# A change to a kernel

A Trainium2 kernel in Tile. Each change is traced through the code before it is run; then its result is given, and at the end why.

## The inputs

From the reference program:

~~~python
D_MODEL = 1024
BATCH = 1
SEQ = 512
DEPTH = 2
MEM_LEN = 256
ROPE_THETA = 10000.0
EPS = 1e-6
Q_BLOCK = 128
MAX_POS_OFFSET = 4096
DIFF_HEADS = 8
DIFF_HEAD_DIM = 64
DIFF_V_DIM = 2 * DIFF_HEAD_DIM
DIFF_QK_W = DIFF_HEADS * 2 * DIFF_HEAD_DIM
DIFF_V_W = DIFF_HEADS * DIFF_V_DIM
MLA_HEADS = 8
MLA_Q_LORA = 384
MLA_KV_LORA = 256
MLA_NOPE_DIM = 64
MLA_ROPE_DIM = 32
MLA_V_DIM = 64
MLA_QK_DIM = MLA_NOPE_DIM + MLA_ROPE_DIM
MLA_V_W = MLA_HEADS * MLA_V_DIM
CROSS_HEADS = 4
CROSS_HEAD_DIM = 128
CROSS_W = CROSS_HEADS * CROSS_HEAD_DIM
N_BRANCHES = 3
D_FF = 4 * D_MODEL
IN_SIZES = (DIFF_QK_W, DIFF_QK_W, DIFF_V_W, MLA_Q_LORA, MLA_KV_LORA + MLA_ROPE_DIM, CROSS_W, N_BRANCHES * D_MODEL)
IN_WIDTH = sum(IN_SIZES)
kernel_name = "hybrid_diffattn_mla_memxattn_sqrelu"
~~~

The reference program's inputs, by name, type and shape:

~~~text
x: float32 [1, 512, 1024]
mem: float32 [1, 256, 1024]
positions: int32 [1, 512]
g_mix: float32 [2, 1024]
w_in: float32 [2, 1024, 7328]
b_gate: float32 [2, 3072]
diff_q_gain: float32 [2, 64]
diff_k_gain: float32 [2, 64]
diff_lambda: float32 [2, 4, 64]
diff_out_gain: float32 [2, 128]
w_diff_o: float32 [2, 1024, 1024]
mla_qa_gain: float32 [2, 384]
w_mla_qb: float32 [2, 384, 768]
mla_kva_gain: float32 [2, 256]
w_mla_kvb: float32 [2, 256, 1024]
mla_q_gain: float32 [2, 96]
mla_k_gain: float32 [2, 96]
w_mla_o: float32 [2, 512, 1024]
mem_gain: float32 [2, 1024]
w_mem_kv: float32 [2, 1024, 1024]
cross_q_gain: float32 [2, 128]
cross_k_gain: float32 [2, 128]
w_cross_o: float32 [2, 512, 1024]
w_out: float32 [2, 1024, 1024]
g_mlp: float32 [2, 1024]
w_mlp1: float32 [2, 1024, 4096]
w_mlp2: float32 [2, 4096, 1024]
~~~

## The kernel

This version passes the check below. Parts that the changes do not touch are left out, as marked.

~~~python
import math
from contextlib import ExitStack
import concourse.bass as bass
import concourse.tile as tile
from concourse import mybir
from concourse.masks import make_causal_mask, make_identity
from concourse._compat import with_exitstack
F32 = mybir.dt.float32
F32R = mybir.dt.float32r
AF = mybir.ActivationFunctionType
ALU = mybir.AluOpType
AX = mybir.AxisListType
P = 128
S = 512
NT = S // P
D = 1024
KT = D // P
L = 2
MEM = 256
EPS = 1e-6
NEG = -1.0e30
PLAN = ["gx:1 K0 gx:1 Q0 gx:1 K1 gx:1 Q1", "gx mem", "xq d0", "d1 ym", "gc:6", "d2 gc", "d3", "gd:5", "gd"]
C_MIX, C_MLP, C_MEM, C_B, C_QA, C_KVA, C_DO, C_MQ, C_MK, C_CQ, C_CK, C_N = 0, 8, 16, 24, 48, 51, 53, 54, 55, 56, 57, 58
INV_FREQ_BITS = [
    1065353216, 1061157137, 1058010522, 1054337179, 1050798235, 1047712804, 1043732615, 1040747895,
    1036831949, 1033475086, 1030116803, 1026341397, 1023510242, 1019364176, 1016180025, 1012562929,
    1008981770, 1005959600, 1001931932, 998911607, 995049015, 991652109, 988353832, 984533390,
    981668463, 977573004, 974350870, 970790694, 967166815, 964208660, 960132947, 957076594,
]
TWO_PI = [6.3125, -0.029296875, -1.9073486328125e-05, 1.2516975402832031e-06, 3.958120942115784e-09,
          1.0913936421275139e-11, -6.536993168992922e-13]
MAGIC = 12582912.0
class Entry:
    def __init__(self, fn, units=()):
        self.fn, self.units = fn, list(units)
def merge(att, gemm):
# ... lines 37 to 39 left out
    j = 0
    for i, a in enumerate(att):
        out.append(a)
        while j < m and j * n < (i + 1) * m:
# ... lines 44 to 48 left out
def tile_trunk(ctx: ExitStack, tc: tile.TileContext, x_t, mem_t, mem_n, pos, ifr, gcol, grow, w_ck, w_cq, w_kvb, w_qb,
               w_mem, w_xq, w_d, w_g, w_oc, w_om, w_od, w_out, w_1, w_2, out):
    nc = tc.nc
    V, A, G, T = nc.vector, nc.scalar, nc.gpsimd, nc.tensor
    def pool(name, bufs, **kw):
        return ctx.enter_context(tc.tile_pool(name=name, bufs=bufs, **kw))
    RB, NB = 3, 4
    cst = pool("cst", 1)
    sm = pool("sm", 2)
    pw_raw, pw_hi, pw_lo = pool("wraw", RB), pool("whi", NB), pool("wlo", NB)
    pools = {n: pool(n, b) for n, b in (("H", 16), ("O", 16), ("X", 8), ("G", 1), ("B", 24), ("scr", 5), ("PT", 4))}
    p_p = pool("P", 3)
    PS = {n: pool("ps_" + n, b, space=bass.MemoryType.PSUM) for n, b in (("acc", 2), ("s", 3), ("tp", 2), ("o", 1))}
    dram = pool("dram", 1, space=bass.MemoryType.DRAM)
    cnt = [0]
    def nm(s):
        cnt[0] += 1
        return f"{s}{cnt[0]}"
    def tl(which, dt=F32):
        return pools[which].tile([P, 512], dt, tag=which, name=nm(which))
    def ps(which):
        return PS[which].tile([P, 512], F32, tag="ps" + which, name=nm("ps" + which))
    def ct(name, shape, dt=F32):
        return cst.tile(shape, dt, tag=name, name=name)
    def small(tag, n, bufs=2):
        return sm.tile([P, n], F32, tag=tag, name=nm(tag), bufs=bufs)
    def copy_to(o, i):
        A.activation(out=o, in_=i, func=AF.Copy)
    def scale_to(o, i, col):
        A.activation(out=o, in_=i, func=AF.Copy, scale=col)
    def split_into(hi, lo, src):
        A.activation(out=hi, in_=src, func=AF.Copy)
        V.tensor_tensor(out=lo, in0=src, in1=hi, op=ALU.subtract)
    def split_scaled(hi, lo, src, col):
        A.activation(out=hi, in_=src, func=AF.Copy, scale=col)
        V.scalar_tensor_tensor(out=lo, in0=src, scalar=col, in1=hi, op0=ALU.mult, op1=ALU.subtract)
    def mm3(o, l, r, first, last, **kw):
        T.matmul(o, lhsT=l[0], rhs=r[0], start=first, stop=False, **kw)
        T.matmul(o, lhsT=l[0], rhs=r[1], start=False, stop=False, **kw)
        T.matmul(o, lhsT=l[1], rhs=r[0], start=False, stop=last, **kw)
    ident = ct("ident", [P, P])
    make_identity(nc, ident)
    mask = ct("mask", [P, P])
    make_causal_mask(nc, mask, mask_val=NEG)
    ones = ct("ones", [P, 1])
    G.memset(ones, 1.0)
    mhalf = ct("mhalf", [P, 16])
    G.memset(mhalf, -0.5)
    gc = ct("gc", [P, L, C_N])
    A.dma_start(out=gc, in_=gcol)
    posi = ct("posi", [P, NT], mybir.dt.int32)
    A.dma_start(out=posi, in_=pos)
    fr = ct("fr", [P, 32])
    A.dma_start(out=fr, in_=ifr.partition_broadcast(P))
    gr = ct("gr", [P, L, 128])
    A.dma_start(out=gr, in_=grow[:, 0:128].partition_broadcast(P))
    def rsq(o, e, n):
        G.tensor_tensor(out=o, in0=e, in1=mhalf[:, :n], op=ALU.pow)
    cosd, sind, nsind = ct("cosd", [P, NT, 32]), ct("sind", [P, NT, 32]), ct("nsind", [P, NT, 32])
    am, bm = ct("am", [P, NT, 32]), ct("bm", [P, NT, 32])
    hb = ct("hb", [P, L, 24])
    neglam = ct("neglam", [P, L])
    dgain = ct("dgain", [P, L])
    def trig():
        posf = small("posf", NT, 1)
        V.tensor_copy(out=posf, in_=posi)
        z = tl("B")
        r, k1, k2, t = (z[:, i * 128:(i + 1) * 128].rearrange("p (t f) -> p t f", t=NT) for i in range(4))
        V.tensor_tensor(out=r, in0=posf.unsqueeze(2).broadcast_to([P, NT, 32]), in1=fr.unsqueeze(1).broadcast_to([P, NT, 32]), op=ALU.mult)
        def rnd(o, i, inv, mul):
            V.tensor_scalar(o, i, inv, MAGIC, ALU.mult, ALU.add)
            V.tensor_scalar(o, o, MAGIC, mul, ALU.subtract, ALU.mult)
        def sub(k, c, o=r):
            V.scalar_tensor_tensor(out=o, in0=k, scalar=-c, in1=r, op0=ALU.mult, op1=ALU.add)
# ... lines 123 to 140 left out
        for i in range(4):
            sub(k2, q[i])
        V.tensor_scalar(r, r, 3.1415925, -3.1415925, ALU.min, ALU.max)
        A.activation(out=sind, in_=r, func=AF.Sin)
        A.activation(out=t, in_=r, func=AF.Sin, scale=0.5)
        V.tensor_tensor(out=t, in0=t, in1=t, op=ALU.mult)
        V.tensor_scalar(cosd, t, -2.0, 1.0, ALU.mult, ALU.add)
        V.tensor_scalar(nsind, sind, -1.0, None, ALU.mult)
        G.tensor_copy(out=am[:, :, 0:16], in_=cosd[:, :, ::2])
        G.tensor_copy(out=am[:, :, 16:32], in_=cosd[:, :, ::2])
        G.tensor_copy(out=bm[:, :, 0:16], in_=nsind[:, :, ::2])
        G.tensor_copy(out=bm[:, :, 16:32], in_=sind[:, :, ::2])
        lvt = tl("B")
        A.dma_start(out=lvt.rearrange("p (l d) -> p l d", l=L), in_=grow[:, 128:384].partition_broadcast(P))
# ... lines 155 to 166 left out
    def mem_stats():
        sq4 = small("mss4", 4, 1)
        for t in range(2):
            for j in range(2):
                mt, junk = tl("B"), tl("B")
                A.dma_start(out=mt, in_=mem_n[t * P:(t + 1) * P, j * 512:(j + 1) * 512])
                A.activation(out=junk, in_=mt, func=AF.Square, accum_out=sq4[:, 2 * t + j:2 * t + j + 1])
        ss = small("mss", 2, 1)
        V.tensor_reduce(out=ss, in_=sq4.rearrange("p (t j) -> p t j", t=2), axis=AX.X, op=ALU.add)
        ms = small("msm", 2, 1)
        V.tensor_scalar(ms, ss, 1.0 / D, EPS, ALU.mult, ALU.add)
        mst["r"] = small("rmem", 2, 1)
        rsq(mst["r"], ms, 2)
        mst["eps"] = small("epsm", 2, 1)
        V.tensor_scalar(mst["eps"], ms, EPS, None, ALU.mult)
    xs_dram = dram.tile([D, S], F32, name="xs_dram")
    st = {}
    def feed(l, k, xt, gbase, dst, sqs):
        hi, lo = tl(dst, F32R), tl(dst, F32R)
        split_scaled(hi, lo, xt, gc[:, l, gbase + k:gbase + k + 1])
# ... lines 187 to 193 left out
    def new_sqs():
        return tl("scr")
    def tok_sums(sqs):
        q = ps("tp")
        for t in range(NT):
            T.matmul(q[:, t:t + 1], lhsT=sqs[:, t * P:(t + 1) * P], rhs=ones, start=True, stop=True)
        return q
    def row_stats(sqs):
        q = tok_sums(sqs)
        ms = small("ms", 4)
        V.tensor_scalar(ms, q[:, :NT], 1.0 / D, EPS, ALU.mult, ALU.add)
        r = small("r", 4)
        rsq(r, ms, 4)
        q2 = ps("tp")
        for t in range(NT):
            T.matmul(q2[:, t * P:(t + 1) * P], lhsT=r[:, t:t + 1].broadcast_to([P, P]), rhs=ident, start=True, stop=True)
        R = sm.tile([P, 512], F32, tag="R", name=nm("R"), bufs=1)
        A.activation(out=R, in_=q2, func=AF.Copy)
        ex = small("epsx", 4)
        V.tensor_scalar(ex, ms, EPS, None, ALU.mult)
        return r, ex, R
    prog = []
    def tok(h, k, t):
        return h[k][0][:, t * P:(t + 1) * P], h[k][1][:, t * P:(t + 1) * P]
    def chunk256(units_of, h_of, ntok, done):
        state = {}
        def part(u):
            def fn(w):
                hh = h_of()
                if u == 0:
                    state["ps"] = [ps("acc") for _ in range(ntok // 2)]
                for tp in range(ntok // 2):
                    for kk in range(4):
                        k = 4 * u + kk
                        for ti in range(2):
                            o = state["ps"][tp][:, ti * 256:(ti + 1) * 256]
                            mm3(o, hh(k, 2 * tp + ti), (w[0][0][:, kk, :], w[0][1][:, kk, :]), k == 0 and ti == 0, k == KT - 1 and ti == 1)
                    if u == 1:
                        done(tp, state["ps"][tp])
            return fn
        return [Entry(part(u), [units_of[:, 4 * u:4 * u + 4, :]]) for u in range(2)]
    def layer(l):
        col = lambda c, n=P: gc[:n, l, c:c + 1]
        s = {}
        def build_rope():
            for qk in range(2):
                a = sm.tile([P, NT, 64], F32, tag=f"ra{qk}", name=nm("ra"), bufs=1)
                b = sm.tile([P, NT, 64], F32, tag=f"rb{qk}", name=nm("rb"), bufs=1)
                for half in range(2):
                    g = gr[:, l, qk * 64 + half * 32:qk * 64 + (half + 1) * 32].unsqueeze(1).broadcast_to([P, NT, 32])
                    G.tensor_tensor(out=a[:, :, half * 32:(half + 1) * 32], in0=cosd, in1=g, op=ALU.mult)
                    G.tensor_tensor(out=b[:, :, (1 - half) * 32:(2 - half) * 32], in0=(sind if half == 0 else nsind), in1=g, op=ALU.mult)
                s["rope", qk] = (a, b)
        def begin():
            if l == 0:
                sqs = new_sqs()
                h = []
                xts = []
                for k in range(KT):
                    xt = tl("X")
                    nc.sync.dma_start(out=xt, in_=x_t[k * P:(k + 1) * P, :])
                    xts.append(xt)
                    if k in (0, 2, 5):
                        load_raw()
                for k, xt in enumerate(xts):
                    h.append(feed(0, k, xt, C_MIX, "H", sqs))
                st["h"], st["sqs"] = h, sqs
            s["h"] = st["h"]
        def stats():
            s["r"], s["epsx"], s["R"] = row_stats(st["sqs"])
            if l == 0:
                trig()
            build_rope()
            ex = s["epsx"]
            s["ex64"], s["ex128"] = small("ex64", 4), small("ex128", 4)
            V.tensor_scalar(s["ex64"], ex, 64.0, None, ALU.mult)
            V.tensor_scalar(s["ex128"], ex, 128.0, None, ALU.mult)
        def mem_begin(w):
            mh = []
            for i in range(4):
# ... lines 274 to 276 left out
                for j in range(2):
                    sl = slice(j * 256, (j + 1) * 256)
                    split_scaled(hi[:, sl], lo[:, sl], raw[:, sl], col(C_MEM + 2 * i + j))
                mh.append((hi, lo))
            s["mh"] = mh
            s["mk"], s["mv"] = [], []
        def mem_h():
            def g(k, t):
                o = (k % 2) * 256 + t * P
                return s["mh"][k // 2][0][:, o:o + P], s["mh"][k // 2][1][:, o:o + P]
            return g
        def mem_chunk(c):
            def done(tp, q):
                if c < 2:
                    y = tl("scr")
                    A.activation(out=y, in_=q, func=AF.Copy)
                    z = tl("scr")
                    A.activation(out=z, in_=y, func=AF.Square)
                    ss = small("ss", 8, 4)
                    V.tensor_reduce(out=ss[:, :4], in_=z.rearrange("p (g d) -> p g d", d=128), axis=AX.X, op=ALU.add)
                    e = small("e", 8, 4)
                    V.scalar_tensor_tensor(out=e[:, :4].rearrange("p (t h) -> p t h", t=2), in0=ss[:, :4].rearrange("p (t h) -> p t h", t=2), scalar=1.0 / 128,
                                           in1=mst["eps"].unsqueeze(2).broadcast_to([P, 2, 2]), op0=ALU.mult, op1=ALU.add)
                    f = small("f", 8, 4)
                    rsq(f[:, :4], e[:, :4], 4)
                    yv = y.rearrange("p (g d) -> p g d", d=128)
                    V.tensor_tensor(out=yv, in0=yv, in1=f[:, :4].unsqueeze(2).broadcast_to([P, 4, 128]), op=ALU.mult)
                    tp_ = ps("tp")
                    for h in range(2):
                        for t in range(2):
                            T.transpose(tp_[:, h * 256 + t * P:h * 256 + (t + 1) * P], in_=yv[:, t * 2 + h, :], identity=ident)
                    o = tl("B")
                    scale_to(o, tp_, col(C_CK))
                    s["mk"].append(o)
                else:
                    hi, lo = tl("B", F32R), tl("B", F32R)
                    for t in range(2):
                        sl = slice(t * 256, (t + 1) * 256)
                        split_scaled(hi[:, sl], lo[:, sl], q[:, sl], mst["r"][:, t:t + 1])
                    s["mv"].append((hi, lo))
            return chunk256(w_mem[l, c], mem_h, 2, done)
        def x_h():
            return lambda k, t: tok(s["h"], k, t)
        def xq_chunk(c):
            def done(tp, q):
                if tp == 0:
                    s["xq", c] = [tl("B") for _ in range(2)]
                y = tl("scr")
                A.activation(out=y, in_=q, func=AF.Copy)
                z = tl("scr")
                A.activation(out=z, in_=y, func=AF.Square)
                ss = small("ss", 8, 4)
                V.tensor_reduce(out=ss[:, :4], in_=z.rearrange("p (g d) -> p g d", d=128), axis=AX.X, op=ALU.add)
                e = small("e", 8, 4)
                V.tensor_tensor(out=e[:, :4].rearrange("p (t h) -> p t h", t=2), in0=ss[:, :4].rearrange("p (t h) -> p t h", t=2),
                                in1=s["ex128"][:, 2 * tp:2 * tp + 2].unsqueeze(2).broadcast_to([P, 2, 2]), op=ALU.add)
                f = small("f", 8, 4)
                rsq(f[:, :4], e[:, :4], 4)
                yv = y.rearrange("p (g d) -> p g d", d=128)
                V.tensor_tensor(out=yv, in0=yv, in1=f[:, :4].unsqueeze(2).broadcast_to([P, 4, 128]), op=ALU.mult)
                tp_ = ps("tp")
                for h in range(2):
                    for t in range(2):
                        T.transpose(tp_[:, h * 256 + t * P:h * 256 + (t + 1) * P], in_=yv[:, t * 2 + h, :], identity=ident)
                for h in range(2):
                    scale_to(s["xq", c][h][:, tp * 256:(tp + 1) * 256], tp_[:, h * 256:(h + 1) * 256], col(C_CQ))
            return chunk256(w_xq[l, c], x_h, 4, done)
# ... lines 344 to 364 left out
                tp_ = ps("tp")
# ... lines 366 to 372 left out
            V.scalar_tensor_tensor(out=c, in0=ssk, scalar=1.0 / 256, in1=s["epsx"], op0=ALU.mult, op1=ALU.add)
# ... lines 374 to 395 left out
        def cq_item(i):
            def fn(w):
                q = ps("acc")
                for k in range(KT):
                    mm3(q, (w[0][0][:, k, :], w[0][1][:, k, :]), s["h"][k], k == 0, k == KT - 1)
                hi, lo = tl("B", F32R), tl("B", F32R)
                z = tl("scr")
                split_scaled(hi, lo, q, col(C_QA + i))
                A.activation(out=z, in_=q, func=AF.Square)
                if i == 0:
                    s["cq"] = []
                    s["sqq"] = z
                else:
                    V.tensor_tensor(out=s["sqq"], in0=s["sqq"], in1=z, op=ALU.add)
                s["cq"].append((hi, lo))
            return Entry(fn, [w_cq[l, i]])
        def cq_finish():
            t_ = tok_sums(s["sqq"])
            e = small("eq96", 4)
            V.scalar_tensor_tensor(out=e, in0=t_[:, :NT], scalar=1.0 / 384, in1=s["epsx"], op0=ALU.mult, op1=ALU.add)
            V.tensor_scalar(e, e, 96.0 * EPS, None, ALU.mult)
            s["eq96"] = e
        def heads_T(src, dst, gcolumn):
            for h in range(4):
                tp_ = ps("tp")
                for t in range(NT):
                    T.transpose(tp_[:96, t * P:(t + 1) * P], in_=src[t][:, h * 96:(h + 1) * 96], identity=ident)
                o = tl("B")
                scale_to(o[:96, :], tp_[:96, :], gcolumn)
                dst.append(o)
        def kvb_item(hf):
            def fn(w):
                kn = [tl("O") for _ in range(2)]
                vv = [(tl("B", F32R), tl("B", F32R)) for _ in range(2)]
                kc = []
                for t in range(NT):
                    q = ps("acc")
                    for k in range(2):
                        mm3(q, tok(s["ckv"], k, t), (w[0][0][:, k, :], w[0][1][:, k, :]), k == 0, k == 1)
                    sl = slice((t % 2) * 256, (t % 2 + 1) * 256)
                    A.activation(out=kn[t // 2][:, sl], in_=q[:, :256], func=AF.Copy)
                    split_scaled(vv[t // 2][0][:, sl], vv[t // 2][1][:, sl], q[:, 256:512], s["skv"][:, t:t + 1])
                for tp in range(2):
                    z = tl("scr")
                    A.activation(out=z, in_=kn[tp], func=AF.Square)
                    ss = small("ss", 8, 4)
                    V.tensor_reduce(out=ss, in_=z.rearrange("p (g d) -> p g d", d=64), axis=AX.X, op=ALU.add)
                    ssv = ss.rearrange("p (t h) -> p t h", t=2)
                    bc = lambda a: a[:, 2 * tp:2 * tp + 2].unsqueeze(2).broadcast_to([P, 2, 4])
                    V.tensor_tensor(out=ssv, in0=ssv, in1=bc(s["ssr"]), op=ALU.add)
                    V.scalar_tensor_tensor(out=ssv, in0=ssv, scalar=1.0 / 96, in1=bc(s["epsk"]), op0=ALU.mult, op1=ALU.add)
                    f = small("f", 8, 4)
                    rsq(f, ss, 8)
                    for ti in range(2):
                        t = 2 * tp + ti
                        c = tl("O")
                        cv = c[:, :384].rearrange("p (h d) -> p h d", h=4)
                        fh = f[:, ti * 4:ti * 4 + 4].unsqueeze(2)
                        V.tensor_tensor(out=cv[:, :, 0:64], in0=kn[tp][:, ti * 256:(ti + 1) * 256].rearrange("p (h d) -> p h d", h=4),
                                        in1=fh.broadcast_to([P, 4, 64]), op=ALU.mult)
                        V.tensor_tensor(out=cv[:, :, 64:96], in0=s["kr"][:, t, :].unsqueeze(1).broadcast_to([P, 4, 32]),
                                        in1=fh.broadcast_to([P, 4, 32]), op=ALU.mult)
                        kc.append(c)
                s["kT", hf], s["v", hf] = [], vv
                heads_T(kc, s["kT", hf], col(C_MK, 96))
            return Entry(fn, [w_kvb[l, hf]])
        def qb_item(hf):
            def fn(w):
                qt = []
                for t in range(NT):
                    q = ps("acc")
                    for k in range(3):
                        wu, kk = (w[0], k) if k < 2 else (w[1], 0)
                        mm3(q[:, :384], tok(s["cq"], k, t), (wu[0][:, kk, :], wu[1][:, kk, :]), k == 0, k == 2)
                    c = tl("O")
                    A.activation(out=c[:, :384], in_=q[:, :384], func=AF.Copy)
                    z = tl("scr")
                    A.activation(out=z[:, :384], in_=c[:, :384], func=AF.Square)
                    ss = small("ss", 8, 4)
                    V.tensor_reduce(out=ss[:, :4], in_=z[:, :384].rearrange("p (h d) -> p h d", h=4), axis=AX.X, op=ALU.add)
                    e = small("e", 8, 4)
                    V.tensor_scalar(e[:, :4], ss[:, :4], s["eq96"][:, t:t + 1], None, ALU.add)
                    f = small("f", 8, 4)
                    rsq(f[:, :4], e[:, :4], 4)
                    cv = c[:, :384].rearrange("p (h d) -> p h d", h=4)
                    x = cv[:, :, 64:96].rearrange("p h (b d) -> p h b d", b=2)
                    rt = sm.tile([P, 128], F32, tag="rt", name=nm("rt"), bufs=2)
                    rv = rt.rearrange("p (h b d) -> p h b d", h=4, b=2)
                    tab = lambda a: a[:, t, :].rearrange("p (b d) -> p b d", b=2).unsqueeze(1).broadcast_to([P, 4, 2, 16])
                    V.tensor_tensor(out=rv, in0=x[:, :, ::-1, :], in1=tab(bm), op=ALU.mult)
                    V.tensor_tensor(out=x, in0=x, in1=tab(am), op=ALU.mult)
                    V.tensor_tensor(out=x, in0=x, in1=rv, op=ALU.add)
                    V.tensor_tensor(out=cv, in0=cv, in1=f[:, :4].unsqueeze(2).broadcast_to([P, 4, 96]), op=ALU.mult)
                    qt.append(c)
                s["qT", hf] = []
                heads_T(qt, s["qT", hf], col(C_MQ, 96))
            return Entry(fn, [w_qb[l, hf][:, 0:2, :], w_qb[l, hf][:, 2:3, :]])
        def diff_chunk(p, c):
            def done(tp, q):
                if tp == 0:
                    s["d", p, c] = [tl("B") for _ in range(2)] if c == 2 else [(tl("B", F32R), tl("B", F32R)) for _ in range(2)]
                dst = s["d", p, c]
                if c == 2:
                    for ti in range(2):
                        t = 2 * tp + ti
                        A.activation(out=dst[tp][:, ti * 256:(ti + 1) * 256], in_=q[:, ti * 256:(ti + 1) * 256], func=AF.Copy, scale=s["r"][:, t:t + 1])
                    return
                y = tl("scr")
                A.activation(out=y, in_=q, func=AF.Copy)
                z = tl("scr")
                A.activation(out=z, in_=y, func=AF.Square)
                ss = small("ss", 8, 4)
                V.tensor_reduce(out=ss, in_=z.rearrange("p (g d) -> p g d", d=64), axis=AX.X, op=ALU.add)
                e = small("e", 8, 4)
                sv, ev = (a.rearrange("p (t g) -> p t g", t=2) for a in (ss, e))
                bc = lambda a: a[:, 2 * tp:2 * tp + 2].unsqueeze(2).broadcast_to([P, 2, 4])
                if c == 0:
                    V.tensor_tensor(out=ev, in0=sv, in1=bc(s["ex64"]), op=ALU.add)
                else:
                    V.scalar_tensor_tensor(out=ev, in0=sv, scalar=1.0 / 64, in1=bc(s["epsx"]), op0=ALU.mult, op1=ALU.add)
                f = small("f", 8, 4)
                rsq(f, e, 8)
                a_, b_ = s["rope", c]
                for ti in range(2):
                    yv = y[:, ti * 256:(ti + 1) * 256].rearrange("p (g b d) -> p g b d", g=4, b=2)
                    zv = z[:, ti * 256:(ti + 1) * 256].rearrange("p (g b d) -> p g b d", g=4, b=2)
                    tab = lambda a: a[:, 2 * tp + ti, :].rearrange("p (b d) -> p b d", b=2).unsqueeze(1).broadcast_to([P, 4, 2, 32])
                    V.tensor_tensor(out=zv, in0=yv[:, :, ::-1, :], in1=tab(b_), op=ALU.mult)
                    V.tensor_tensor(out=yv, in0=yv, in1=tab(a_), op=ALU.mult)
                V.tensor_tensor(out=y, in0=y, in1=z, op=ALU.add)
                yg = y.rearrange("p (g d) -> p g d", d=64)
                V.tensor_tensor(out=yg, in0=yg, in1=f.unsqueeze(2).broadcast_to([P, 8, 64]), op=ALU.mult)
                tp_ = ps("tp")
                for h in range(2):
                    for t in range(2):
                        T.transpose(tp_[:, h * 256 + t * P:h * 256 + (t + 1) * P], in_=y[:, t * 256 + h * P:t * 256 + (h + 1) * P], identity=ident)
                sl = slice(tp * 256, (tp + 1) * 256)
                for h in range(2):
                    split_into(dst[h][0][:, sl], dst[h][1][:, sl], tp_[:, h * 256:(h + 1) * 256])
            return chunk256(w_d[l, c, p], x_h, 4, done)
        def scores(N, qk, causal, ssum, diff):
            if N <= 256 and not diff:
                b = ps("s")
                sv = [b[:, m * N:(m + 1) * N] for m in range(2)]
                both = b[:, :2 * N].rearrange("p (m n) -> p m n", m=2)
            else:
                sw = [ps("s") for _ in range(2)]
                sv = [b[:, :N] for b in sw]
                both = None
            nmx = small("nmx", 2, 6)
            if diff:
                for i, (a, b) in enumerate(((0, 0), (0, 1), (1, 0))):
                    for m in range(2):
                        T.matmul(sw[m][:, :max(N, 256)], lhsT=qk[m][0][a], rhs=qk[m][1][b], start=i == 0, stop=i == 2)
            else:
                for m in range(2):
                    T.matmul(sv[m], lhsT=qk[m][0], rhs=qk[m][1], start=True, stop=True)
            if both is not None:
                if causal:
                    dg = both[:, :, N - P:N]
                    V.tensor_tensor(out=dg, in0=dg, in1=mask.unsqueeze(1).broadcast_to([P, 2, P]), op=ALU.add)
                V.tensor_reduce(out=nmx, in_=both, axis=AX.X, op=ALU.max, negate=True)
            else:
                for m in range(2):
                    dg = sv[m][:, N - P:N]
                    V.tensor_tensor(out=dg, in0=dg, in1=mask, op=ALU.add)
                for m in range(2):
                    V.tensor_reduce(out=nmx[:, m:m + 1], in_=sv[m], axis=AX.X, op=ALU.max, negate=True)
            pt = p_p.tile([P, 2, 512], F32, tag="P", name=nm("P"))
            for m in range(2):
                A.activation(out=pt[:, m, :N], in_=sv[m], func=AF.Exp, bias=nmx[:, m:m + 1], accum_out=ssum[m])
            if diff:
                c = small("c", 1, 4)
                V.reciprocal(out=c, in_=ssum[1])
                V.scalar_tensor_tensor(out=c, in0=ssum[0], scalar=neglam[:, l:l + 1], in1=c, op0=ALU.mult, op1=ALU.mult)
                V.scalar_tensor_tensor(out=pt[:, 0, :N], in0=pt[:, 1, :N], scalar=c, in1=pt[:, 0, :N], op0=ALU.mult, op1=ALU.add)
            return pt
        def pv_tok(pt, nb, o, vs):
            tp_ = ps("tp")
            for j in range(nb):
                T.transpose(tp_[:, j * P:(j + 1) * P], in_=pt[:, 0, j * P:(j + 1) * P], identity=ident)
            w = tl("PT")
            copy_to(w[:, :nb * P], tp_[:, :nb * P])
            for j in range(nb):
                T.matmul(o, lhsT=w[:, j * P:(j + 1) * P], rhs=vs(j), start=j == 0, stop=j == nb - 1)
# ... lines 581 to 585 left out
        def turned(blocks):
            tp_ = ps("tp")
            n = len(blocks) * P
            for i, b in enumerate(blocks):
                T.transpose(tp_[:, i * P:(i + 1) * P], in_=b, identity=ident)
            hi, lo = tl("PT", F32R), tl("PT", F32R)
# ... lines 592 to 600 left out
            tp_ = ps("tp")
# ... lines 602 to 610 left out
        def cross_att(h):
            c, hh = h // 2, h % 2
            def unit(qp):
                def fn(w):
                    if qp == 0:
                        s["co"] = ps("o")
                    cs = small("osum2", 2, 3)
                    kk = s["mk"][c][:, hh * 256:(hh + 1) * 256]
                    pt = scores(256, [(s["xq", c][hh][:, q * P:(q + 1) * P], kk) for q in (2 * qp, 2 * qp + 1)], False, [cs[:, m:m + 1] for m in range(2)], False)
                    scaled(pt, 256, cs)
                    w = turned([pt[:, m, j * P:(j + 1) * P] for j in range(2) for m in range(2)])
                    for j in range(2):
                        mm3(s["co"][:, qp * 256:(qp + 1) * 256], tuple(z[:, j * 256 + hh * P:j * 256 + (hh + 1) * P] for z in s["mv"][c]), tuple(z[:, j * 256:(j + 1) * 256] for z in w), j == 0, j == 1)
                    if qp == 1:
                        o_split("oc")
                return Entry(fn)
            return [unit(0), unit(1)]
        def mla_att(hp):
            hf, h0 = hp // 2, (hp % 2) * 2
            def unit(qi):
                def fn(w):
                    N = P * (qi + 1)
                    cs = small("osum2", 2, 3)
                    qk = [(s["qT", hf][h0 + m][:96, qi * P:(qi + 1) * P], s["kT", hf][h0 + m][:96, :N]) for m in range(2)]
                    pt = scores(N, qk, True, [cs[:, m:m + 1] for m in range(2)], False)
                    scaled(pt, N, cs)
                    if qi % 2 == 0:
                        s["pe"] = pt
                        return
                    pair = (s["pe"], pt)
                    o = ps("o")
                    ov = o.rearrange("p (m q t) -> p m q t", m=2, q=2)
                    for j in range(qi + 1):
                        g = 1 if j == qi else 0
                        w = turned([x[:, m, j * P:(j + 1) * P] for m in range(2) for x in pair[g:]])
                        f = (j % 2) * 256 + h0 * 64
                        mm3(ov[:, :, 1, :] if g else o, tuple(z[:, f:f + P] for z in s["v", hf][j // 2]),
                            tuple(z[:, :256] if g else z for z in w), j == 0, j == qi, skip_group_check=True)
                    if qi == 1:
                        s["oT"] = tl("O", F32R), tl("O", F32R)
                    hi, lo = s["oT"]
                    sl = slice((qi - 1) * P, (qi + 1) * P)
                    for m in range(2):
                        r = slice(m * 64, (m + 1) * 64)
                        split_into(hi[r, sl], lo[r, sl], o[r, m * 256:(m + 1) * 256])
                    if qi == NT - 1:
                        s.setdefault("om", []).append((hi, lo))
                return Entry(fn)
            return [unit(q) for q in range(NT)]
        def diff_att(h):
            p, hh = h // 2, h % 2
            def unit(qi):
                def fn(w):
                    if qi == 0:
                        s["co"], s["cs"] = ps("o"), small("osum", 8, 3)
                    N = P * (qi + 1)
                    o, cs = s["co"], s["cs"].rearrange("p (m q) -> p m q", m=2)
                    q_, k_, v_ = (s["d", p, c] for c in range(3))
                    W = max(N, 256)
                    qk = [([z[m * 64:(m + 1) * 64, qi * P:(qi + 1) * P] for z in q_[hh]], [z[m * 64:(m + 1) * 64, :W] for z in k_[hh]]) for m in range(2)]
                    vf = lambda j: v_[j // 2][:, (j % 2) * 256 + hh * P:(j % 2) * 256 + (hh + 1) * P]
                    pt = scores(N, qk, True, [cs[:, m, qi:qi + 1] for m in range(2)], True)
                    pv_tok(pt, qi + 1, o[:, qi * P:(qi + 1) * P], vf)
                    if qi == NT - 1:
                        oc = o_copy()
                        z = tl("scr")
                        A.activation(out=z, in_=oc, func=AF.Square)
                        ss = small("ss", 8, 4)
                        V.tensor_reduce(out=ss[:, :4], in_=z.rearrange("p (g d) -> p g d", g=4), axis=AX.X, op=ALU.add)
                        e = small("e", 8, 4)
                        V.tensor_tensor(out=e[:, :4], in0=cs[:, 0, :], in1=cs[:, 0, :], op=ALU.mult)
                        V.scalar_tensor_tensor(out=e[:, :4], in0=e[:, :4], scalar=128.0 * EPS, in1=ss[:, :4], op0=ALU.mult, op1=ALU.add)
# ... lines 683 to 685 left out
                return Entry(fn)
            return [unit(q) for q in range(NT)]
        def gate_item(b, ft, where):
            def fn(w):
                q = ps("acc")
                for k in range(KT):
                    mm3(q, (w[0][0][:, k, :], w[0][1][:, k, :]), s["h"][k], k == 0, k == KT - 1)
                g = tl(where)
                V.tensor_tensor(out=g, in0=q, in1=s["R"], op=ALU.mult)
                A.activation(out=g, in_=g, func=AF.Tanh, scale=0.5, bias=hb[:, l, b * 8 + ft:b * 8 + ft + 1])
                s["g", b, ft] = g
            return Entry(fn, [w_g[l, b * 8 + ft]])
        def y_mix(q, b, ft, first):
            g = s["g", b, ft]
            if first:
                s["m", ft] = g
                V.scalar_tensor_tensor(out=g, in0=g, scalar=1.0, in1=q, op0=ALU.add, op1=ALU.mult)
            else:
                V.scalar_tensor_tensor(out=g, in0=g, scalar=1.0, in1=q, op0=ALU.add, op1=ALU.mult)
                V.tensor_tensor(out=s["m", ft], in0=s["m", ft], in1=g, op=ALU.add)
        def y4_item(w_o, key, b, fp, first):
            def fn(w):
                for i in range(2):
                    q = ps("acc")
                    for k in range(4):
                        mm3(q, (w[0][0][:, i * 4 + k, :], w[0][1][:, i * 4 + k, :]), s[key][k], k == 0, k == 3)
                    y_mix(q, b, 2 * fp + i, first)
            return Entry(fn, [w_o[l, fp]])
# ... lines 714 to 726 left out
        def out_item(ft):
            def fn(w):
# ... lines 729 to 735 left out
                V.scalar_tensor_tensor(out=xt, in0=q, scalar=0.5, in1=xt, op0=ALU.mult, op1=ALU.add)
                s["h2"].append(feed(l, ft, xt, C_MLP, "O", s["sq2"]))
                if ft == KT - 1:
                    _, _, s["R2"] = row_stats(s["sq2"])
            return Entry(fn, [w_out[l, ft]])
        def u_item(qr, j):
            def fn(w):
                q = ps("s")
                for k in range(KT):
                    mm3(q, (w[0][0][:, k, :], w[0][1][:, k, :]), s["h2"][k], k == 0, k == KT - 1)
                z = tl("scr")
                V.scalar_tensor_tensor(out=z, in0=q, scalar=0.0, in1=s["R2"], op0=ALU.max, op1=ALU.mult)
                hi, lo = (tl("H" if qr % 2 == 0 else "B", F32R) for _ in range(2))
                A.activation(out=hi, in_=z, func=AF.Square)
                A.activation(out=z, in_=z, func=AF.Square)
                V.tensor_tensor(out=lo, in0=z, in1=hi, op=ALU.subtract)
                s.setdefault(("u", qr), []).append((hi, lo))
            return Entry(fn, [w_1[l, qr * 8 + j]])
# ... lines 754 to 763 left out
                    nc.sync.dma_start(out=out[ft * P:(ft + 1) * P, :], in_=xt)
                    return
                if ft == 0:
                    st["sqs"], st["h"] = new_sqs(), []
                st["h"].append(feed(l + 1, ft, xt, C_MIX, "H", st["sqs"]))
                nc.sync.dma_start(out=xs_dram[ft * P:(ft + 1) * P, :], in_=xt)
            return Entry(fn, [w_2[l, qr, ft]])
        def gy4(w_o, key, b, first):
            r = []
            for fp in range(4):
                r += [gate_item(b, 2 * fp, "G"), gate_item(b, 2 * fp + 1, "G"), y4_item(w_o, key, b, fp, first)]
            return r
        def dpair(p):
            return diff_chunk(p, 0) + diff_chunk(p, 1) + diff_chunk(p, 2)
        e = [Entry(lambda w: begin())]
        gx = [gate_item(1, ft, "X") for ft in range(KT)]
        ym = [y4_item(w_om, "om", 1, fp, True) for fp in range(4)]
        gc_ = gy4(w_oc, "oc", 2, False)
        gd = [gate_item(0, ft, "B") for ft in range(KT)]
        d0, d1, d2, d3 = (dpair(p) for p in range(4))
        cross = sum([cross_att(h) for h in range(4)], [])
        mem = sum([mem_chunk(c) for c in range(4)], [])
        e += [Entry(ck_item, [w_ck[l][:, 0:2, :], w_ck[l][:, 2:5, :], w_ck[l][:, 5:8, :]]), cq_item(0), Entry(lambda w: stats()), cq_item(1), Entry(lambda w: ck_finish()), cq_item(2), Entry(lambda w: cq_finish())]
        pre = ([Entry(lambda w: mem_stats())] if l == 0 else []) + [Entry(mem_begin)]
        K0, K1, Q0, Q1 = [kvb_item(0)], [kvb_item(1)], [qb_item(0)], [qb_item(1)]
        xq = xq_chunk(0) + xq_chunk(1)
        groups = {"gx": gx, "K0": K0, "K1": K1, "Q0": Q0, "Q1": Q1, "mem": pre + mem, "xq": xq, "d0": d0, "d1": d1, "d2": d2, "d3": d3, "ym": ym, "gc": gc_, "gd": gd}
        def take(spec):
            r = []
            for t in spec.split():
                n, _, k = t.partition(":")
                k = int(k) if k else len(groups[n])
                r += groups[n][:k]
                groups[n] = groups[n][k:]
            return r
        phases = [[], mla_att(0) + mla_att(1), mla_att(2) + mla_att(3), cross, diff_att(0) + diff_att(1), diff_att(2) + diff_att(3),
                  diff_att(4) + diff_att(5), diff_att(6) + diff_att(7), []]
        for a, sp in zip(phases, PLAN):
            e += merge(a, take(sp))
        assert not any(groups.values())
        e += [y8_item(ft) for ft in range(KT)]
        e += [out_item(ft) for ft in range(KT)]
        u = lambda q: [u_item(q, j) for j in range(8)]
        d = lambda q: [w2_item(q, ft) for ft in range(KT)]
        e += u(0) + u(1) + d(0) + u(2) + d(1) + u(3) + d(2) + d(3)
        return e
# ... lines 810 to 814 left out
    def load_raw():
        ap = units[len(raws)]
        a, b = ap.shape[1], ap.shape[2]
        t = pw_raw.tile([P, 1024], F32, tag="wraw", name=nm("wraw"))
        nc.sync.dma_start(out=t[:, :a * b].rearrange("p (a b) -> p a b", a=a), in_=ap)
        raws.append((t, a, b))
    def do_split():
        t, a, b = raws[len(splits)]
        hi = pw_hi.tile([P, 1024], F32R, tag="whi", name=nm("whi"))
        lo = pw_lo.tile([P, 1024], F32R, tag="wlo", name=nm("wlo"))
        split_into(hi[:, :a * b], lo[:, :a * b], t[:, :a * b])
        splits.append(tuple(z[:, :a * b].rearrange("p (a b) -> p a b", a=a) for z in (hi, lo)))
    for i, e in enumerate(prog):
        if i == 0:
            e.fn([])
# ... lines 830 to 839 left out
_INS = ["x_t", "mem_t", "mem_n", "pos", "ifr", "gcol", "grow", "w_ck", "w_cq", "w_kvb", "w_qb", "w_mem", "w_xq", "w_d", "w_g",
        "w_oc", "w_om", "w_od", "w_out", "w_1", "w_2"]
def _layout(np, i):
    def blk(w, n):
        k, m = w.shape
        return w.reshape(k // P, P, m // n, n).transpose(2, 1, 0, 3)
    def each(f):
        return np.ascontiguousarray(np.stack([f(l) for l in range(L)]))
    w_in = i["w_in"]
    d = {}
    d["x_t"] = np.ascontiguousarray(i["x"][0].T)
    d["mem_n"] = np.ascontiguousarray(i["mem"][0])
    d["mem_t"] = np.ascontiguousarray(i["mem"][0].T.reshape(KT, P, MEM).transpose(1, 0, 2))
    d["pos"] = np.ascontiguousarray(i["positions"][0].reshape(NT, P).T)
    d["ifr"] = np.array(INV_FREQ_BITS, np.uint32).view(np.float32)
    def cols(l):
        def c(v):
            return v.reshape(-1, P).T
        def pad(v):
            z = np.zeros((P, 1), np.float32)
            z[:v.shape[0], 0] = v
            return z
        return np.concatenate([c(i["g_mix"][l]), c(i["g_mlp"][l]), c(i["mem_gain"][l]), c(i["b_gate"][l]), c(i["mla_qa_gain"][l]), c(i["mla_kva_gain"][l]),
                               c(i["diff_out_gain"][l]), pad(i["mla_q_gain"][l]), pad(i["mla_k_gain"][l]), c(i["cross_q_gain"][l]), c(i["cross_k_gain"][l])], axis=1)
    d["gcol"] = np.ascontiguousarray(np.stack([cols(l) for l in range(L)], axis=1))
    d["grow"] = each(lambda l: np.concatenate([i["diff_q_gain"][l], i["diff_k_gain"][l], i["diff_lambda"][l].reshape(-1)]))
    d["w_ck"] = each(lambda l: blk(w_in[l][:, 3456:3744], 288)[0])
    d["w_cq"] = each(lambda l: blk(w_in[l][:, 3072:3456], P))
    def kvb(l):
        w = i["w_mla_kvb"][l].reshape(256, 2, 4, 2, 64).transpose(0, 1, 3, 2, 4).reshape(256, 1024)
        return blk(w, 512)
    d["w_kvb"] = each(kvb)
    d["w_qb"] = each(lambda l: blk(i["w_mla_qb"][l], 384))
    d["w_mem"] = each(lambda l: blk(i["w_mem_kv"][l], 256))
    d["w_xq"] = each(lambda l: blk(w_in[l][:, 3744:4256], 256))
    d["w_d"] = each(lambda l: np.stack([blk(w_in[l][:, c * 1024:(c + 1) * 1024], 256) for c in range(3)]))
    d["w_g"] = each(lambda l: blk(w_in[l][:, 4256:7328], P))
    def pairs(w):
        b = blk(w, P)
        return b.reshape(4, 2, P, 4, P).transpose(0, 2, 1, 3, 4).reshape(4, P, 8, P)
    d["w_oc"] = each(lambda l: pairs(i["w_cross_o"][l]))
    d["w_om"] = each(lambda l: pairs(i["w_mla_o"][l]))
    d["w_od"] = each(lambda l: blk(i["w_diff_o"][l], P))
    d["w_out"] = each(lambda l: blk(i["w_out"][l], P))
    d["w_1"] = each(lambda l: blk(i["w_mlp1"][l], P))
    d["w_2"] = each(lambda l: np.stack([blk(i["w_mlp2"][l][q * 1024:(q + 1) * 1024], P) for q in range(4)]))
    return d
def kernel(**inputs):
    import numpy as _np
    import concourse.bacc as _bacc
    import concourse.tile as _tile
    from concourse import mybir as _mybir
    from concourse.bass_utils import run_bass_kernel_spmd as _run
# ... lines 893 to 895 left out
    for name in _INS:
        a = data[name]
        arrays[f"in_{name}_dram"] = a
        args.append(nc.dram_tensor(f"in_{name}_dram", a.shape, _mybir.dt.from_np(a.dtype), kind="ExternalInput").ap())
    args.append(nc.dram_tensor("out_0_dram", (D, S), _mybir.dt.float32, kind="ExternalOutput").ap())
# ... lines 901 to 903 left out
    got = r.results[0]["out_0_dram"]
    return _np.ascontiguousarray(got.T).reshape(1, S, D)
~~~

## The check

Each version is built for the chip and then run in the instruction-level simulator with its race detector on. The run must end, and the outputs must be finite and agree with the reference within bounds. A version can fail by a data race, a semaphore race, a deadlock, NaN or inf, wrong values, a read of memory that it has not written, or a refusal by the build. The simulator fills memory that was never written with NaN and refuses most reads of bytes that still belong to an earlier tile. Tile gives a tile its slot at its first write; tiles of one tag take their slots in the order in which the code first writes them, while other ready work may be reordered; a deadlock over slots is found when the kernel is built.

## Change 1, to the kernel above

~~~diff
--- before.py
+++ after.py
@@ -102,6 +102,7 @@
     A.dma_start(out=fr, in_=ifr.partition_broadcast(P))
     gr = ct("gr", [P, L, 128])
     A.dma_start(out=gr, in_=grow[:, 0:128].partition_broadcast(P))
+    V.tensor_scalar(gr[:, :, 64:128], gr[:, :, 64:128], 8.0, None, ALU.mult)
     def rsq(o, e, n):
         G.tensor_tensor(out=o, in0=e, in1=mhalf[:, :n], op=ALU.pow)
     cosd, sind, nsind = ct("cosd", [P, NT, 32]), ct("sind", [P, NT, 32]), ct("nsind", [P, NT, 32])
@@ -236,14 +237,15 @@
         col = lambda c, n=P: gc[:n, l, c:c + 1]
         s = {}
         def build_rope():
+            a = sm.tile([P, NT, 2, 64], F32, tag="ra", name=nm("ra"), bufs=1)
+            b = sm.tile([P, NT, 2, 64], F32, tag="rb", name=nm("rb"), bufs=1)
             for qk in range(2):
-                a = sm.tile([P, NT, 64], F32, tag=f"ra{qk}", name=nm("ra"), bufs=1)
-                b = sm.tile([P, NT, 64], F32, tag=f"rb{qk}", name=nm("rb"), bufs=1)
                 for half in range(2):
+                    sl = slice(half * 32, (half + 1) * 32)
                     g = gr[:, l, qk * 64 + half * 32:qk * 64 + (half + 1) * 32].unsqueeze(1).broadcast_to([P, NT, 32])
-                    G.tensor_tensor(out=a[:, :, half * 32:(half + 1) * 32], in0=cosd, in1=g, op=ALU.mult)
-                    G.tensor_tensor(out=b[:, :, (1 - half) * 32:(2 - half) * 32], in0=(sind if half == 0 else nsind), in1=g, op=ALU.mult)
-                s["rope", qk] = (a, b)
+                    G.tensor_tensor(out=a[:, :, qk, sl], in0=cosd, in1=g, op=ALU.mult)
+                    G.tensor_tensor(out=b[:, :, qk, sl], in0=(sind if half == 0 else nsind), in1=g, op=ALU.mult)
+            s["rope"] = (a, b)
         def begin():
             if l == 0:
                 sqs = new_sqs()
@@ -490,16 +492,22 @@
                 s["qT", hf] = []
                 heads_T(qt, s["qT", hf], col(C_MQ, 96))
             return Entry(fn, [w_qb[l, hf][:, 0:2, :], w_qb[l, hf][:, 2:3, :]])
-        def diff_chunk(p, c):
+        def v_chunk(p):
             def done(tp, q):
                 if tp == 0:
-                    s["d", p, c] = [tl("B") for _ in range(2)] if c == 2 else [(tl("B", F32R), tl("B", F32R)) for _ in range(2)]
-                dst = s["d", p, c]
-                if c == 2:
-                    for ti in range(2):
-                        t = 2 * tp + ti
-                        A.activation(out=dst[tp][:, ti * 256:(ti + 1) * 256], in_=q[:, ti * 256:(ti + 1) * 256], func=AF.Copy, scale=s["r"][:, t:t + 1])
-                    return
+                    s["dv", p] = [tl("B") for _ in range(2)]
+                for ti in range(2):
+                    t = 2 * tp + ti
+                    A.activation(out=s["dv", p][tp][:, ti * 256:(ti + 1) * 256], in_=q[:, ti * 256:(ti + 1) * 256], func=AF.Copy, scale=s["r"][:, t:t + 1])
+            return chunk256(w_d[l, 8 + p], x_h, 4, done)
+        def head_chunk(h):
+            def done(tp, q):
+                if tp == 0:
+                    qh, ql, kk = ([tl("B", F32R) for _ in range(2)] for _ in range(3))
+                    s["dh", h] = qh, ql, kk
+                    for m in range(2):
+                        G.memset(ql[m][(1 - m) * 64:(2 - m) * 64, :].bitcast(F32), 0.0)
+                qh, ql, kk = s["dh", h]
                 y = tl("scr")
                 A.activation(out=y, in_=q, func=AF.Copy)
                 z = tl("scr")
@@ -508,31 +516,33 @@
                 V.tensor_reduce(out=ss, in_=z.rearrange("p (g d) -> p g d", d=64), axis=AX.X, op=ALU.add)
                 e = small("e", 8, 4)
                 sv, ev = (a.rearrange("p (t g) -> p t g", t=2) for a in (ss, e))
-                bc = lambda a: a[:, 2 * tp:2 * tp + 2].unsqueeze(2).broadcast_to([P, 2, 4])
-                if c == 0:
-                    V.tensor_tensor(out=ev, in0=sv, in1=bc(s["ex64"]), op=ALU.add)
-                else:
-                    V.scalar_tensor_tensor(out=ev, in0=sv, scalar=1.0 / 64, in1=bc(s["epsx"]), op0=ALU.mult, op1=ALU.add)
+                V.tensor_tensor(out=ev, in0=sv, in1=s["ex64"][:, 2 * tp:2 * tp + 2].unsqueeze(2).broadcast_to([P, 2, 4]), op=ALU.add)
                 f = small("f", 8, 4)
                 rsq(f, e, 8)
-                a_, b_ = s["rope", c]
+                a_, b_ = s["rope"]
                 for ti in range(2):
-                    yv = y[:, ti * 256:(ti + 1) * 256].rearrange("p (g b d) -> p g b d", g=4, b=2)
-                    zv = z[:, ti * 256:(ti + 1) * 256].rearrange("p (g b d) -> p g b d", g=4, b=2)
-                    tab = lambda a: a[:, 2 * tp + ti, :].rearrange("p (b d) -> p b d", b=2).unsqueeze(1).broadcast_to([P, 4, 2, 32])
-                    V.tensor_tensor(out=zv, in0=yv[:, :, ::-1, :], in1=tab(b_), op=ALU.mult)
-                    V.tensor_tensor(out=yv, in0=yv, in1=tab(a_), op=ALU.mult)
-                V.tensor_tensor(out=y, in0=y, in1=z, op=ALU.add)
+                    v4 = lambda x: x[:, ti * 256:(ti + 1) * 256].rearrange("p (c g d) -> p c g d", c=2, g=2)
+                    tab = lambda x: x[:, 2 * tp + ti, :, :].unsqueeze(2).broadcast_to([P, 2, 2, 64])
+                    V.tensor_tensor(out=v4(z), in0=v4(y), in1=tab(b_), op=ALU.mult)
+                    V.tensor_tensor(out=v4(y), in0=v4(y), in1=tab(a_), op=ALU.mult)
+                rv = lambda x: x.rearrange("p (g b d) -> p g b d", g=8, b=2)
+                V.tensor_tensor(out=rv(y), in0=rv(y), in1=rv(z)[:, :, ::-1, :], op=ALU.add)
                 yg = y.rearrange("p (g d) -> p g d", d=64)
                 V.tensor_tensor(out=yg, in0=yg, in1=f.unsqueeze(2).broadcast_to([P, 8, 64]), op=ALU.mult)
                 tp_ = ps("tp")
-                for h in range(2):
+                for c in range(2):
                     for t in range(2):
-                        T.transpose(tp_[:, h * 256 + t * P:h * 256 + (t + 1) * P], in_=y[:, t * 256 + h * P:t * 256 + (h + 1) * P], identity=ident)
+                        T.transpose(tp_[:, c * 256 + t * P:c * 256 + (t + 1) * P], in_=y[:, t * 256 + c * P:t * 256 + (c + 1) * P], identity=ident)
                 sl = slice(tp * 256, (tp + 1) * 256)
-                for h in range(2):
-                    split_into(dst[h][0][:, sl], dst[h][1][:, sl], tp_[:, h * 256:(h + 1) * 256])
-            return chunk256(w_d[l, c, p], x_h, 4, done)
+                for m in range(2):
+                    own, oth = slice(m * 64, (m + 1) * 64), slice((1 - m) * 64, (2 - m) * 64)
+                    qs, ks = tp_[own, 0:256], tp_[own, 256:512]
+                    copy_to(qh[m][own, sl], qs)
+                    copy_to(kk[m][own, sl], ks)
+                    copy_to(qh[m][oth, sl], qs)
+                    V.tensor_tensor(out=ql[m][own, sl], in0=qs, in1=qh[m][own, sl], op=ALU.subtract)
+                    V.tensor_tensor(out=kk[m][oth, sl], in0=ks, in1=kk[m][own, sl], op=ALU.subtract)
+            return chunk256(w_d[l, h], x_h, 4, done)
         def scores(N, qk, causal, ssum, diff):
             if N <= 256 and not diff:
                 b = ps("s")
@@ -544,9 +554,9 @@
                 both = None
             nmx = small("nmx", 2, 6)
             if diff:
-                for i, (a, b) in enumerate(((0, 0), (0, 1), (1, 0))):
-                    for m in range(2):
-                        T.matmul(sw[m][:, :max(N, 256)], lhsT=qk[m][0][a], rhs=qk[m][1][b], start=i == 0, stop=i == 2)
+                for m in range(2):
+                    for i in range(2):
+                        T.matmul(sw[m][:, :max(N, 256)], lhsT=qk[m][0][i], rhs=qk[m][1], start=i == 0, stop=i == 1)
             else:
                 for m in range(2):
                     T.matmul(sv[m], lhsT=qk[m][0], rhs=qk[m][1], start=True, stop=True)
@@ -665,9 +675,10 @@
                         s["co"], s["cs"] = ps("o"), small("osum", 8, 3)
                     N = P * (qi + 1)
                     o, cs = s["co"], s["cs"].rearrange("p (m q) -> p m q", m=2)
-                    q_, k_, v_ = (s["d", p, c] for c in range(3))
+                    qh, ql, kk = s["dh", h]
+                    v_ = s["dv", p]
                     W = max(N, 256)
-                    qk = [([z[m * 64:(m + 1) * 64, qi * P:(qi + 1) * P] for z in q_[hh]], [z[m * 64:(m + 1) * 64, :W] for z in k_[hh]]) for m in range(2)]
+                    qk = [([z[m][:, qi * P:(qi + 1) * P] for z in (qh, ql)], kk[m][:, :W]) for m in range(2)]
                     vf = lambda j: v_[j // 2][:, (j % 2) * 256 + hh * P:(j % 2) * 256 + (hh + 1) * P]
                     pt = scores(N, qk, True, [cs[:, m, qi:qi + 1] for m in range(2)], True)
                     pv_tok(pt, qi + 1, o[:, qi * P:(qi + 1) * P], vf)
@@ -774,7 +785,7 @@
                 r += [gate_item(b, 2 * fp, "G"), gate_item(b, 2 * fp + 1, "G"), y4_item(w_o, key, b, fp, first)]
             return r
         def dpair(p):
-            return diff_chunk(p, 0) + diff_chunk(p, 1) + diff_chunk(p, 2)
+            return v_chunk(p) + head_chunk(2 * p) + head_chunk(2 * p + 1)
         e = [Entry(lambda w: begin())]
         gx = [gate_item(1, ft, "X") for ft in range(KT)]
         ym = [y4_item(w_om, "om", 1, fp, True) for fp in range(4)]
@@ -872,7 +883,10 @@
     d["w_qb"] = each(lambda l: blk(i["w_mla_qb"][l], 384))
     d["w_mem"] = each(lambda l: blk(i["w_mem_kv"][l], 256))
     d["w_xq"] = each(lambda l: blk(w_in[l][:, 3744:4256], 256))
-    d["w_d"] = each(lambda l: np.stack([blk(w_in[l][:, c * 1024:(c + 1) * 1024], 256) for c in range(3)]))
+    def dcols(l):
+        c = w_in[l][:, :3072].reshape(D, 3, 8, 128)
+        return np.concatenate([blk(c[:, 0:2, :, :].transpose(0, 2, 1, 3).reshape(D, 2048), 256), blk(c[:, 2].reshape(D, 1024), 256)])
+    d["w_d"] = each(dcols)
     d["w_g"] = each(lambda l: blk(w_in[l][:, 4256:7328], P))
     def pairs(w):
         b = blk(w, P)
~~~

### Trace

1. Hunks in order.
 - Constants: `V.tensor_scalar(gr[:, :, 64:128], ..., 8.0, ...)` scales the k gains in place.
 - `build_rope`: tags `ra`, `rb` become `[P, NT, 2, 64]`, replacing `ra0/ra1/rb0/rb1`. The swap of halves leaves table b.
 - `diff_chunk` splits into `v_chunk(p)` (two B tiles) and `head_chunk(h)` (six B tiles: `qh`, `ql`, `kk`, two each, with a GpSimd memset of half of each `ql`).
 - Rope arithmetic, transposes and PSUM evacuation are rewritten over y, z and one `tp` bank per call.
 - `scores`: two diff matmuls per map in place of three, K=128 in place of 64.
 - `diff_att` reads `s["dh", h]` and `s["dv", p]`.
 - `dpair` order becomes v, head 2p, head 2p+1.
 - Host `w_d` becomes `(L, 12, P, 8, 256)`.
 The pool line `("B", 24)` is not in the diff.

2. Host layout. `c[:, 0:2].transpose(0, 2, 1, 3)` gives columns head, q/k, 128, so block h is q_h then k_h, 256 wide. The v blocks follow at indices 8 to 11, which `w_d[l, 8 + p]` reads. `units_of[:, 4*u:4*u+4, :]` fits `[P, 8, 256]`. Consistent.

3. Gain. Old k factor: (ss/64 + epsx)^-1/2 = 8·(ss + 64·epsx)^-1/2. The new code uses `ex64` for all groups, and 8 sits in `gr[:, :, 64:128]`, read by `qk=1` for both layers. The multiply follows the DMA into the same tile, which Tile orders.

4. Rope. Old: z0 = y1·nsind·g1 and z1 = y0·sind·g0. New: z0 = y0·sind·g0 and z1 = y1·nsind·g1, then `in1=rv(z)[:, :, ::-1, :]` adds z1 to half 0. Same sums. `tab` is `[P,2,64]` broadcast to `[P,2,2,64]`, matching (c, g, d).

5. Scores. For map m, `qh` carries rounded q on both halves, and `kk` carries k-hi on own and k-lo on oth: the first matmul gives qh·kh + qh·kl. `ql` is the residue on own and zero on oth: it adds ql·kh. The same three products as before. Is each byte written? `ql[oth]` by the memset; `ql[own]` and the `qh`, `kk` halves by five evacuations per m over both `tp` values. Yes.

6. Operands. `kk[m][oth] = ks - kk[m][own]` has one PSUM and one SBUF input, within the one-PSUM-input rule the Trainium skill gives for VectorE. The memset touches SBUF only, legal for GpSimd. Whether the builder minds `.bitcast(F32)` feeding an F32R matmul, the Trainium skill does not say.

7. Slots of tag B. Old pair: 4 + 4 + 2 = 10. New pair: 2 + 6 + 6 = 14. Does 24 still hold? `merge` is partly left out; its printed condition `j * n < (i + 1) * m` places the gemm entries. With n=8, m=10 the totals emitted after each unit are 2, 3, 4, 5, 7, 8, 9, 10. `done` runs in entries 1, 3, 5, 7, 9.

8. Phase 2 (`mla_att(2)+mla_att(3)` with `xq d0`). Start: hf=1 has qT 4, kT 4, v 4; mk 2; mv 4: 18. xq adds 4; `mla_att(2)` frees 4; v adds 2: 20. Head 0 after unit 5 asks for 6: 26. The two missing slots come from unit 7's scores, the last readers of four qT/kT tiles, which need `s` and `P` but no `tp`. They free before the blocked evacuation must finish. Head 1 follows unit 7, after all 8 go: 18 + 6 = 24. No lock here.

9. Phase 3 (`cross` with `d1 ym`). Start: mk 2 + mv 4 + xq 4 + d0 14 = 24, all slots. v of pair 1 (2 tiles) comes after unit 0 and head 2 (6 tiles) after unit 2. First writes in head 2's order: ql0, ql1, qh0, kk0, qh1, kk1.

10. What can free meanwhile without a new `tp` tile after head 2's? In code order head 2's two `tp` tiles (tp=0, tp=1) precede those of cross unit 3, whose `turned` writes `tp`, with only two `tp` buffers. Scores of later units may run ahead as far as `P` allows: 3 buffers, held by units 3, 4, 5 until their `turned`. Unit 1 scores free xq[0][0]; unit 3's free xq[0][1] and mk[0]; unit 5's free xq[1][0]. Four slots in all. Unit 6 needs a fourth `P` buffer.

11. Does that model agree with the passing code? Old start 20, c=0 adds 4: 24. c=1 asks for 4; the same four run-ahead releases give exactly 4. It fits, which supports the model.

12. New: four releases cover dv[0], dv[1], ql0, ql1. Then `copy_to(qh[m][own, sl], qs)` with m=0 needs a fifth slot. Held: d0 14, mv 4, xq[1][1], mk[1], plus these four: 24. The next release is the mv[0] pair, after unit 3's `mm3`, which needs unit 3's `turned`, which needs a `tp` tile. Both `tp` buffers hold head 2's transposes: the tp=0 tile waits to be read into `qh`, and the tp=1 tile is written next in tag order and waits for the same `qh`. A closed cycle.

13. Could d0 tiles go early? They are read in `diff_att(0)` and `(1)`; no unit of those can finish `pv_tok` without `tp`. Their scores also need a `P` tile that follows cross units 6 and 7.

14. Phase 4 gives a second count: before `diff_att(0)` completes, d0 and d1 together need 28 of 24. dh of head 0 is released only after unit 3's scores, the fourth `P` tile, while head 3's two `tp` tiles wait for its `qh`. The same knot.

15. Remaining places: `ra`/`rb` total bytes equal the four old tags. `s["dh", h]`, `s["dv", p]` are written in `tp == 0`, before the reads in `diff_att`. No PSUM bank is shared in a new way.

16. Weighing: arithmetic, layout and operands close; the bitcast memset is a minor unknown. B grows from 10 to 14 tiles per pair with 24 slots unchanged, and the cycle of step 12 holds under the tag order. The forecast is a deadlock over slots, found while the kernel is built.

Verdict before the run: it deadlocks (chance of passing: 7 in 100).

### Result

The version deadlocked.

~~~text
DeadlockException: Deadlock detected!
Tile ra1877_9726 (needed by I-9728, InstTensorTensor from kernel.py::246) is waiting for a slot of tag 'ra' of pool 'sm' (bufs=1); all of that tag's slots are held by ra90_486.
Tile rb1878_9727 (needed by I-9729, InstTensorTensor from kernel.py::247) is waiting for a slot of tag 'rb' of pool 'sm' (bufs=1); all of that tag's slots are held by rb91_487.
Tile X1351_6623 (needed by I-6624, InstDMACopy from kernel.py::735) is waiting for a slot of tag 'X' of pool 'X' (bufs=8); all of that tag's slots are held by X124_648, X160_790, X207_964, X243_1106, X295_1294, X300_1328, X319_1405, X324_1439.
Tile pstp731_3479 (needed by I-3480, InstMatmult from kernel.py::600) is waiting for a slot of tag 'pstp' of pool 'ps_tp' (bufs=2); all of that tag's slots are held by pstp716_3390, pstp722_3445.
Tile P795_3814 (needed by I-3815, InstActivation from kernel.py::576) is waiting for a slot of tag 'P' of pool 'P' (bufs=3); all of that tag's slots are held by P729_3472, P745_3561, P779_3747.
Tile B706_3367 (needed by I-3400, InstActivation from kernel.py::76) is waiting for a slot of tag 'B' of pool 'B' (bufs=24); all of that tag's slots are held by B435_1877, B436_1878, B463_2012, B464_2013, B566_2556, B567_2557, B590_2715, B591_2716, B592_2717, B593_2718, B594_2719, B595_2720, B641_2980, B642_2981, B643_2982, B644_2983, B645_2984, B646_2985, B676_3189, B677_3190, B705_3366, B707_3368, B708_3369, B709_3370.
Tile pss823_3939 (needed by I-3943, InstMatmult from kernel.py::559) is waiting for a slot of tag 'pss' of pool 'ps_s' (bufs=3); all of that tag's slots are held by pss793_3809, pss806_3871, pss822_3938.
Tile G842_4045 (needed by I-4046, InstTensorTensor from kernel.py::705) is waiting for a slot of tag 'G' of pool 'G' (bufs=1); all of that tag's slots are held by G830_3986.
[cut]
~~~

## Trying a fix

Steps 9 to 12 found this cycle. B706, head 2's `qh[1]`, waits at line 76; B holds 24 tiles, with B705 and B707 to B709 already head 2's. pstp716 and pstp722 fill `ps_tp`. `PLAN` must postpone head chunks until earlier heads release B slots. The message is cut.

~~~diff
--- before.py
+++ after.py
@@ -20,5 +20,5 @@
 EPS = 1e-6
 NEG = -1.0e30
-PLAN = ["gx:1 K0 gx:1 Q0 gx:1 K1 gx:1 Q1", "gx mem", "xq d0", "d1 ym", "gc:6", "d2 gc", "d3", "gd:5", "gd"]
+PLAN = ["gx:1 K0 gx:1 Q0 gx:1 K1 gx:1 Q1", "gx mem", "xq d0:4", "d0 ym", "d1 gc:6", "d2 gc", "d3", "gd:5", "gd"]
 C_MIX, C_MLP, C_MEM, C_B, C_QA, C_KVA, C_DO, C_MQ, C_MK, C_CQ, C_CK, C_N = 0, 8, 16, 24, 48, 51, 53, 54, 55, 56, 57, 58
 INV_FREQ_BITS = [
~~~

In code order, cross starts with 18 B tiles and head 1 makes at most 24. Pair 1 starts beside 14: v and head 2 make 22, head 0 releases six after its unit 3, and head 3 restores 22. Pair 2 repeats this; pair 3 stays within 22. The space total is unchanged. Moved `gc` and `ym` entries could still meet tight `G`, `acc` or `O` slots, and value or bitcast faults may have been hidden, but passing is likely. Chance of passing: 80 in 100.

The patched version passed the check.

The pass confirms that the new order leaves no cycle over slots, and that the `.bitcast(F32)` memset and the values pass; the patched version was not run on a chip. The patch cures the fault. It gives up running pair 1's chunks beside cross attention and head 1's beside `mla_att`. The cause's "must postpone" is too strong: fewer live tiles would also do. The forecast's counts rest partly on left-out lines of `merge`.

## Why change 1 failed

Rule, from the message and the build's slot rule: a tile whose tag has no free slot waits for a release, and that release may not depend on the waiting tile. What protected these lines before the change was the size of a pair: pair 0 held 10 B tiles, so cross attention opened at 20, and 4 free plus 6 released met pair 1's 10.

On a chip. The build stops while the instructions are being ordered, so no program exists and nothing reaches a chip.

The trace in hindsight. The forecast was right. Steps 9 and 12 decided it: tag full, then B against `tp`. Step 10 is false at "as far as `P` allows" and "Four slots in all": unit 6 does need a fourth `P` buffer for its exponentials, but xq and mk are read by matmuls, which need only `ps("s")`; six slots free. Step 11's "exactly 4" is therefore six. Step 12's "needs a fifth slot" is the seventh, for `qh[1]`; its held `xq[1][1], mk[1]` were gone, and dv 2, `ql` 2, `qh[0]` and `kk[0]` filled the rest. Step 13 stands: earlier scores hold `s` banks that come free only when their exponentials get a `P` tile. Step 14's "the fourth `P` tile" errs as step 10 does, since unit 3's score matmuls need only `ps("s")`; its second knot was not run. Step 8 slips in the same way where it says that the last readers of the `qT` and `kT` tiles need `P`: they are matmuls and need only `s`, and its count stands. Steps 8 and 9 relied on the partly unseen `merge`. The bitcast that step 6 left open passed in the patched version.

To carry over. When a change makes the tiles of one pool tag larger in number per work item but leaves `bufs` and the interleaving plan, total the live tiles at each phase's start and list the releases that need no other blocked tag. Look for the last reader itself, such as a matmul needing only a PSUM bank, not for the later step of its unit.
